# A change to a kernel

A Trainium2 kernel in raw Bass. Each change is traced through the code before it is run; then its result is given, and at the end why.

## The inputs

From the reference program:

~~~python
D_MODEL = 1024
BATCH = 1
SEQ = 128
DEPTH = 2
DEC_BATCH = 1
DEC_SEQ = 256
PAST_LEN = 128
GRID_W = 64
HEAD_DIM = 64
NA_HEADS = 4
NA_WIN_H = 8
NA_WIN_W = 16
MLA_HEADS = 6
MLA_Q_RANK = 256
MLA_KV_RANK = 128
MLA_NOPE_DIM = 64
MLA_ROPE_DIM = 32
MLA_V_DIM = 64
MLA_QK_DIM = MLA_NOPE_DIM + MLA_ROPE_DIM
SWA_HEADS = 6
SWA_KV_HEADS = 2
SWA_WINDOW = 128
ROPE_BASE = 10000.0
Q_BLOCK = 128
N_EXPERTS = 16
N_EXPERT_GROUPS = 4
EXPERTS_PER_GROUP = N_EXPERTS // N_EXPERT_GROUPS
TOP_K = 2
D_EXPERT = 512
RMS_EPS = 1e-6
N_MOD = 6
NA_IN = 3 * NA_HEADS * HEAD_DIM
MLA_IN = MLA_Q_RANK + MLA_KV_RANK + MLA_ROPE_DIM
SWA_IN = (SWA_HEADS + 2 * SWA_KV_HEADS) * HEAD_DIM
IN_WIDTH = NA_IN + MLA_IN + SWA_IN
MIX_WIDTH = NA_HEADS * HEAD_DIM + MLA_HEADS * MLA_V_DIM + SWA_HEADS * HEAD_DIM
kernel_name = "hybrid_prefix_flow_trunk_step"
~~~

The reference program's inputs, by name, type and shape:

~~~text
x_prompt: float32 [1, 128, 1024]
x_sample: float32 [1, 256, 1024]
c: float32 [1, 1024]
cache_na_k: float32 [1, 2, 128, 4, 64]
cache_na_v: float32 [1, 2, 128, 4, 64]
cache_mla_ckv: float32 [1, 2, 128, 128]
cache_mla_kpe: float32 [1, 2, 128, 32]
cache_swa_k: float32 [1, 2, 128, 2, 64]
cache_swa_v: float32 [1, 2, 128, 2, 64]
c_ctx: float32 [1024]
w_ada: float32 [2, 1024, 6144]
b_ada: float32 [2, 6144]
g_attn: float32 [2, 1024]
w_in: float32 [2, 1024, 1824]
g_mla_q: float32 [2, 256]
w_mla_qb: float32 [2, 256, 576]
g_mla_kv: float32 [2, 128]
w_mla_kvb: float32 [2, 128, 768]
na_rpb: float32 [2, 4, 15, 31]
swa_sink: float32 [2, 6]
w_out: float32 [2, 1024, 1024]
g_ffn: float32 [2, 1024]
w_router: float32 [1024, 16]
b_router: float32 [16]
w_gate: float32 [2, 16, 1024, 512]
w_up: float32 [2, 16, 1024, 512]
w_down: float32 [2, 16, 512, 1024]
g_final: float32 [1024]
~~~

## The kernel

This version passes the check below. Parts that the changes do not touch are left out, as marked.

~~~python
from contextlib import ExitStack
import numpy as np
import concourse.bass as bass
from concourse import mybir
F32 = mybir.dt.float32
F32R = mybir.dt.float32r
BF16 = mybir.dt.bfloat16
I32 = mybir.dt.int32
ALU = mybir.AluOpType
ACT = mybir.ActivationFunctionType
AX = mybir.AxisListType
P = 128
D = 1024
KT = D // P
DEPTH = 2
TP = 128
TS = 256
T = TP + TS
NT = T // P
# ... lines 20 to 22 left out
HD = 64
NAH, NWH, NWW = 4, 8, 16
# ... lines 25 to 28 left out
NE, NG, EPG, TOPK = 16, 4, 4, 2
DE = 512
EPS = 1e-6
# ... lines 32 to 45 left out
ADA_FIRST = [(0, c) for c in range(4)]
ADA_ATT = [(0, c) for c in range(4, 10)] + [(1, c) for c in range(4)]
ADA_ROUTE = [[(0, 10), (0, 11), (1, 8), (1, 9)], [(1, 10), (1, 11)]]
ADA_BETWEEN = [(1, c) for c in range(4, 8)]
ADA_ALL = ADA_FIRST + ADA_ATT + ADA_ROUTE[0] + ADA_BETWEEN + ADA_ROUTE[1]
# ... lines 51 to 111 left out
    put("before", np.tile((e[None, :] < e[:, None]).astype(np.float32).reshape(1, 16), (P, 1)))
    put("tokid", i[:, None] + P * np.arange(NT)[None, :] - BIG)
    return c
def ada_jobs(chunks):
    rows, turned = [f"A{x}{c}" for x, c in chunks], [f"B{x}{c}" for x, c in chunks]
    return [rows[0]] + [j for pair in zip(rows[1:] + [None], turned) for j in pair if j]
def ada_in_step(i):
    if i % 2 or i // 2 > len(ADA_ATT):
        return []
    k = i // 2
    return [f"A{x}{c}" for x, c in ADA_ATT[k:k + 1]] + ([f"B{x}{c}" for x, c in ADA_ATT[k - 1:k]] if k else [])
BETWEEN = [f"{kind}{x}{c}" for kind, i in zip("AAABBBAB", (0, 1, 2, 0, 1, 2, 3, 3)) for x, c in [ADA_BETWEEN[i]]]
BETWEEN_LAST, BETWEEN_ROWS, BETWEEN_SUMS, BETWEEN_SPREAD, BETWEEN_FIRST = (BETWEEN[:4], BETWEEN[4:5], BETWEEN[5:6], BETWEEN[6:7],
                                                                          BETWEEN[7:])
# ... lines 126 to 132 stand in the diff
        for i in range(NS + LAG_PV):
            if i < NS:
                n.append(f"S{i}")
            n += ENTRY.get(i, [])
            if l == 0:
                n += ada_in_step(i)
            if 0 <= i - LAG_T < NS:
# ... lines 140 to 146 stand in the diff
        order += rows if l else ([(1, j) for j in BETWEEN_LAST] + rows[:2] + [(1, j) for j in BETWEEN_ROWS] + rows[2:] +
                                 [(1, j) for j in BETWEEN_SUMS])
    order += ["nfb"] + [f"fo{t}{h}" for h in range(2) for t in range(NT)]
    at, signalled, busy, where = 0, [0] * NB, [None] * NB, {}
    for j in order:
        wide = j[1] in PAIRED if type(j) is tuple else False
# ... lines 153 to 156 left out
        before = {busy[k] for k in taken if busy[k] is not None}
# ... lines 158 to 176 left out
def norm_no(l, which):
    return 2 * l + which
def squares_before(l, which):
    return (PIECES + KT) * l + PIECES * which
def roots_before(l, which):
    return 4 * l + 3 * which
def build(nc, A, C_dram, O):
    with ExitStack() as ctx:
        def sb(name, shape, dt=F32):
            return ctx.enter_context(nc.sbuf_tensor(name, shape, dt))
# ... lines 187 to 190 left out
        def sem(name):
            return ctx.enter_context(nc.semaphore(name))
        ring, ring_r = zip(*(both(f"ring{i}", [P, CW]) for i in range(SLOTS)))
        cst = sb("cst", [P, KEPT_W])
        zT = sb("zT", [P, KT, T])
        hT = sb("hT", [P, KT, T])
        vT = sb("vT", [P, 2, P])
        modT = sb("modT", [P, DEPTH, 48, 2])
        gain = sb("gain", [P, 2, KT, 2])
        sil = sb("sil", [P, 3, 16])
        sil32 = sb("sil32", [P, KT, 32])
        arow = sb("arow", [P, 512])
        identb = sb("identb", [P, P], BF16)
        swab = sb("swab", [P, 2 * TS], BF16)
        sinks = sb("sinks", [P, DEPTH, SH])
        ns = sb("ns", [P, 6, NT])
        st = sb("st", [P, 4, 6, 2])
        nsink = sb("nsink", [P, DEPTH, 3, 2])
        wr = sb("wr", [P, KT, NE])
        brt = sb("brt", [P, NE])
        cnt = sb("cnt", [P, 4])
        cnti = sb("cnti", [P, 2], I32)
        idxg = sb("idxg", [P, NE], I32)
# ... lines 214 to 219 stand in the diff
        work, work_r = both("work", [P, WORK])
        at = [0]
        def carve(n, base=None, src=work):
            if base is not None:
                at[0] = base
            a = at[0]
            at[0] += n
            assert at[0] <= WORK, at[0]
            return src[:, a:a + n]
        def c3(v, a):
            return v.rearrange("p (a b) -> p a b", a=a)
        xrows = c3(carve(NT * D, 0), NT)
# ... lines 232 to 257 left out
        cq = c3(carve(2 * T, pr_at), 2)
        ropet = c3(carve(2 * TS), 2)
        ckvT = carve(TK)
        bpad = carve(TW)
        swq_sw, swk_sw = hT[:, 3:6, 0:TS], arow[:, 0:TS]
        rows_o = hT[:, 6:8, :].rearrange("p a b -> p (a b)")[:, 0:4 * P + RD]
        grow = c3(carve(2 * D, 0), 2)
        xs_hi, xs_lo = (c3(carve(D, src=work_r), KT) for _ in range(2))
        ysb = c3(carve(2 * D), 2)
        sa = carve(DE)
        aT_hi, aT_lo = (c3(carve(DE, src=work_r), 4) for _ in range(2))
        yl_at = at[0]
# ... lines 270 to 276 stand in the diff
        cmp2 = carve(192).rearrange("p (g j i) -> p g j i", j=4, i=4)
        assert at[0] <= 6 * D
        hrow = [grow[:, 0, :], grow[:, 1, :], carve(D, 6 * D)]
        rlog = carve(T)
        yl = carve(2 * NT * D, yl_at).rearrange("p (t k d) -> p t k d", t=NT, k=2)
# ... lines 282 to 285 left out
        hscr = nc.dram_tensor("hscr", [T, D], F32, kind="Internal").ap()
        yscr = nc.dram_tensor("yscr", [TOPK * T, D], F32, kind="Internal").ap()
        bscr = nc.dram_tensor("bscr", [DEPTH * NAH * DRS, GW * TW], F32, kind="Internal").ap()
        bmscr = nc.dram_tensor("bmscr", [P, DEPTH, 2 * NAH * TS], F32, kind="Internal").ap()
        every_bank = ctx.enter_context(nc.psum_tensor("bank", [P, 8, 512], F32))
# ... lines 291 to 296 stand in the diff
        s_vec = sem("s_vec")
        s_swaf = sem("s_swaf")
        s_x = [sem(f"s_x{i}") for i in range(3)]
        s_chainv = sem("s_chainv")
# ... lines 301 to 303 left out
        s_sil = sem("s_sil")
        s_mod = sem("s_mod")
# ... lines 306 to 308 left out
        s_root = sem("s_root")
        s_xn = sem("s_xn")
        s_hv = sem("s_hv")
        s_ha = sem("s_ha")
        s_cache = sem("s_cache")
        s_lat = sem("s_lat")
        s_bs = sem("s_bs")
# ... lines 316 to 328 left out
        s_max = sem("s_max")
        s_snk = sem("s_snk")
        s_nrm = sem("s_nrm")
        s_pv = sem("s_pv")
# ... lines 333 to 338 stand in the diff
        s_cnt = sem("s_cnt")
        s_oneh = sem("s_oneh")
        s_slotp = sem("s_slotp")
        s_slot = sem("s_slot")
# ... lines 343 to 364 left out
        s_gf = {(l, p): [sem(f"s_g_{l}{p}{i}") for i in range(2)] for l in range(DEPTH) for p in range(1, PASSES)}
        s_scf = {(l, p): [sem(f"s_sc_{l}{p}{i}") for i in range(2)] for l in range(DEPTH) for p in range(1, PASSES)}
# ... lines 367 to 380 left out
        def fill_begin(j):
            for b, n in JOB[j][2]:
                nc.tensor.wait_ge(s_evac[b], n)
            return bank(j)
        def filled(j, ins):
            ins.then_inc(s_fill[JOB[j][0]], 1)
        def is_filled(eng, j):
            eng.wait_ge(s_fill[JOB[j][0]], JOB[j][1] + 1)
        def take(eng, j):
            is_filled(eng, j)
            return bank(j)
        def evac(j, ins):
            ins.then_inc(s_evac[JOB[j][0]], 1)
        def read_out(eng, j):
            eng.wait_ge(s_evac[JOB[j][0]], JOB[j][1] + 1)
        class Chain:
            def __init__(self, eng, s):
                self.eng, self.s, self.n = eng, s, 0
            def __call__(self, ins):
                self.n += 1
                ins.then_inc(self.s, 1)
# ... lines 402 to 411 left out
        def sel(cond):
            return slice(TP, T) if cond == 0 else slice(0, TP)
# ... lines 414 to 451 left out
        def _(sp):
# ... lines 453 to 566 left out
            sp.wait_ge(s_store, 16 * 6 * DEPTH)
        @block.tensor
        def _(pe):
            mm = nc.tensor.matmul
            turn_ = nc.tensor.transpose
            def turn4(j, src):
                b = fill_begin(j)
                for k in range(4):
                    last = turn_(b[:, k * P:(k + 1) * P], src(k), ident)
                filled(j, last)
            def piece_sums(l, t, h):
                pe.wait_ge(s_sq, squares_before(l, 0) + 2 * t + h + 1)
                for k in range(4 * h, 4 * h + 4):
                    last = mm(bN[:, t:t + 1], hT[:, k, t * P:(t + 1) * P], ones[:, 0:1], start=(k == 0), stop=(k == KT - 1))
                if (t, h) == (NT - 1, 1):
                    last.then_inc(s_sum, 1)
            def sums_of_added(l):
                pe.wait_ge(s_sqadd, (KT - 1) * (l + 1))
# ... lines 585 to 592 stand in the diff
                    for k in range(nk):
                        last = mm(b[:, t:t + 1], sq[:, k, t * P:(t + 1) * P], ones[:, 0:1], start=(k == 0), stop=(k == nk - 1))
                filled(j, last)
            def spread(j, n):
                pe.wait_ge(s_root, n)
                b = fill_begin(j)
                for t in range(NT):
                    last = mm(b[:, t * P:(t + 1) * P], ns[:, 1, t:t + 1].to_broadcast([P, P]), ident, start=True, stop=True)
                filled(j, last)
            pe.wait_ge(s_const, 16)
            pe.wait_ge(s_vec, 16 * 8)
            b = fill_begin("vecA")
            filled("vecA", turn_(b[:, 0:P], vecs[:, 0, :], ident))
            b = fill_begin("vecB")
            filled("vecB", turn_(b[:, 0:30], vecs[0:30, 1, :], ident[0:30, 0:30]))
            for t in range(NT):
                pe.wait_ge(s_x[t], 16)
                for h in range(2):
                    turn4(f"x{t}{h}", lambda k: xrows[:, t, (4 * h + k) * P:(4 * h + k + 1) * P])
# ... lines 612 to 618 stand in the diff
                    if kind == "A":
                        w = arrived(pe, l, ("ada", x, c)).rearrange("p (k n) -> p k n", k=KT)
                        b = fill_begin((l, j))
                        for k in range(KT):
                            last = mm(b[32 * (k % 4):32 * (k % 4) + 32, :], sil32[:, k, :], w[:, k, :], start=(k < 4), stop=(k >= 4),
                                      skip_group_check=True)
                    else:
                        read_out(pe, (l, f"A{x}{c}"))
                        b = fill_begin((l, j))
                        for k in range(4):
# ... lines 629 to 639 stand in the diff
                    b = fill_begin((l, name))
# ... lines 641 to 653 stand in the diff
                for t in range(NT):
                    proj_rows(f"nav{t}", w, 0, NAH * HD, t)
                w = arrived(pe, l, ("in", 2))[:, 0:KT * 416].rearrange("p (k n) -> p k n", k=KT)
                proj("ckv", w, 0, KR)
                proj("kpe", w, KR - ND, QKD)
                proj("swk", w, KR + RD, P)
# ... lines 660 to 664 left out
                proj("naq0", w, 0, P)
# ... lines 666 to 726 left out
                def scores(i):
# ... lines 728 to 745 left out
                    if t > 0 and g == "swa":
                        for s in range(2):
                            last = mm(b[:, s, 0:TS], identb[:], swab[:, (t - 1) * TS:t * TS], start=False, stop=True,
                                      skip_group_check=True)
# ... lines 750 to 758 left out
                def values(i):
# ... lines 760 to 767 left out
                    for k, c in enumerate(chunks):
                        for s, h in enumerate(hs):
                            o = bO[i // 3 % 2][64 * s:64 * s + 64, t * P:(t + 1) * P]
                            v = (vna[:, c, h * HD:(h + 1) * HD] if g == "na" else mv[:, c, h * VD:(h + 1) * VD] if g == "mla"
                                 else swv[:, c, s * HD:(s + 1) * HD])
                            last = mm(o, v, pt[i % 2][:, s, k * P:(k + 1) * P], start=(k == 0), stop=(k == len(chunks) - 1))
                    last.then_inc(s_pv, 1)
                for i in range(NS + LAG_PV):
                    if i < NS:
                        scores(i)
                    entry(i)
                    for j in ada_in_step(i) if l == 0 else []:
                        ada(j)
                    if 0 <= i - LAG_T < NS:
# ... lines 782 to 815 stand in the diff
                pe.wait_ge(s_mask, l + 1)
                m = rw[:, 4, :].rearrange("p (t e) -> p t e", t=NT)
                b = fill_begin((l, "rank"))
                for t in range(NT):
                    for t2 in range(t):
                        mm(b[:, t * NE:(t + 1) * NE], ones, m[:, t2, :], start=(t2 == 0), stop=False)
                    last = mm(b[:, t * NE:(t + 1) * NE], cv("tri"), m[:, t, :], start=(t == 0), stop=True)
                filled((l, "rank"), last)
                for t in range(NT):
                    last = mm(banks[7][:, 0:NE], ones, m[:, t, :], start=(t == 0), stop=(t == NT - 1))
                last.then_inc(s_counted, 1)
                for j in route[5:]:
                    ada(j)
                for bk in range(NB):
                    pe.wait_ge(s_evac[bk], sum(JOB[j][0] == bk for j in LIST[:LIST.index((l, "y00") if l else (1, BETWEEN[0]))]))
# ... lines 831 to 912 left out
                for t in range(NT):
                    pe.wait_ge(s_ysum, l * NT + t + 1)
                    for h in range(2):
                        turn4((l, f"y{t}{h}"), lambda k: yl[:, t, 0, (4 * h + k) * P:(4 * h + k + 1) * P])
# ... lines 917 to 919 left out
                    for j in BETWEEN_ROWS if (l, t) == (0, 0) else []:
                        ada(j, 1)
                for h in range(2):
                    piece_sums(l + 1, NT - 1, h)
                for j in BETWEEN_SUMS if l == 0 else []:
                    ada(j, 1)
            spread("nfb", roots_before(DEPTH, 0) + 1)
            for h in range(2):
                if h == 0:
                    pe.wait_ge(s_hv, 4 * norm_no(DEPTH, 0) + 1)
                else:
                    read_out(pe, "nfb")
                for t in range(NT):
                    turn4(f"fo{t}{h}", lambda k: hT[:, 4 * h + k, t * P:(t + 1) * P])
        @block.scalar
        def _(act):
            A_ = nc.scalar.activation
            act.wait_ge(s_silx, 1)
            A_(sil[:, 1, :], sil[:, 0, :], ACT.Exp, scale=-1.0).then_inc(s_silx, 1)
            def copy(j, dst, n, rows=slice(0, P), scale=1.0):
                b = take(act, j)
                src = b[rows, 0:n]
                if len(dst.shape) == 3:
                    src = src.rearrange("p (a b) -> p a b", a=dst.shape[1])
                evac(j, A_(dst, src, ACT.Copy, scale=scale))
            for t in range(NT):
                copy(f"x{t}1", zT[:, 4:8, t * P:(t + 1) * P], 512)
            def piece_squares(written):
                for t in range(NT):
                    for h in range(2):
                        read_out(act, written(t, h))
                        x = slice(4 * h, 4 * h + 4), slice(t * P, (t + 1) * P)
                        A_(hT[:, x[0], x[1]], zT[:, x[0], x[1]], ACT.Square).then_inc(s_sq, 1)
            def squares_behind_out(l):
                for n in range(KT):
                    read_out(act, (l, f"op{n}"))
# ... lines 956 to 969 stand in the diff
                    if before >= 0:
                        x = ADA_ALL[before]
                        is_filled(act, (ADA_LAYER[x], "B{}{}".format(*x)))
                    copy((l, j), arow[:], 512)
            for l in range(DEPTH):
                route = ada_jobs(ADA_ROUTE[l])
# ... lines 976 to 982 stand in the diff
                    copy((l, f"nav{t}"), vna[:, t, :], NAH * HD)
                copy((l, "kpe"), kpeT[0:QKD, 0:T], T, rows=slice(0, QKD))
                for t in range(NT):
                    copy((l, f"swv{t}"), swv[:, t, :], P)
                for i in range(2):
                    copy((l, f"naq{i}"), qna[:, i, :], T, scale=SCALE)
                for i in range(2):
                    copy((l, f"nak{i}"), kna[:, i, 0:T], T)
                def swapped_halves(dst, src):
                    half = HD // 2
# ... lines 993 to 1024 left out
                def exps(i):
# ... lines 1026 to 1041 left out
                    for s in range(2):
                        ins = A_(pr[(2 * i + s) % 6][:, 0:n], b[:, s], ACT.Exp, bias=st[:, r, 0, s:s + 1],
                                 accum_out=st[:, r, 1, s:s + 1])
                    evac((l, f"S{i}"), ins)
                    if pair >= 5:
                        A_(st[:, r, 3, :], st[:, r, 2, :], ACT.Exp).then_inc(s_snk, 1)
                def turned(i):
# ... lines 1049 to 1051 left out
                    take(act, (l, f"T{i}"))
                    evac((l, f"T{i}"), A_(pt[i % 2][:, :, 0:n], two_banks((l, f"T{i}"), n), ACT.Copy))
                for i in range(NS + LAG_T):
# ... lines 1055 to 1057 left out
                        exps(i)
                    for j in pieces:
                        ada_row(l, j)
                    if i >= LAG_T:
# ... lines 1062 to 1076 stand in the diff
                    read_out(act, (l, f"hr{t}1"))
                    act.dma_start(hscr[t * P:(t + 1) * P, :], hrow[t]).then_inc(s_hscr, 16)
                for j in route[3:]:
                    ada_row(l, j)
                def experts(p):
                    n = PASSES * l + p
                    def upper(e, kind, slot, i=0, use=0):
# ... lines 1084 to 1089 left out
                        A_(w_hi[:, slot % 2, :], ring[slot][:], ACT.Copy).then_inc(s_hi, 1)
                    def tokens_upper(e):
# ... lines 1092 to 1094 left out
                        A_(xs_hi[:, 4:8, :], bX[1][:].rearrange("p (k s) -> p k s", k=4), ACT.Copy).then_inc(s_xh, 1)
                    def silu(e):
                        act.wait_ge(s_gd, n * NE + e + 1)
                        wait(act, s_at, n * NE + e)
                        A_(sa, bG[:], ACT.Silu).then_inc(s_sg, 1)
                    def turned_upper(e):
                        act.wait_ge(s_at, n * NE + e + 1)
                        wait(act, s_y, n * NE + e)
                        A_(aT_hi, bA[:].rearrange("p (k s) -> p k s", k=4), ACT.Copy).then_inc(s_ah, 1)
                    def rows_out(e, par, stored):
# ... lines 1105 to 1107 left out
                        A_(ysb[:, par, 512:1024], bY[1][:], ACT.Copy).then_inc(s_ys, 1)
# ... lines 1109 to 1158 left out
        def _(v):
            tt, ts, stt, tc = (nc.vector.tensor_tensor, nc.vector.tensor_scalar, nc.vector.scalar_tensor_tensor,
# ... lines 1161 to 1175 left out
            tt(sil32[:, :, 0:2].rearrange("p k c -> p c k"), sil[:, 0, :].rearrange("p (c k) -> p c k", c=2),
               sil[:, 1, :].rearrange("p (c k) -> p c k", c=2), ALU.mult).then_inc(s_sil, 1)
# ... lines 1178 to 1182 left out
            def rsqrt(j, nfeat):
                if j in JOB:
                    b = take(v, j)
                else:
                    v.wait_ge(s_sum, norm_no(*j) + 1)
                    b = bN
                x, y, t1, t2, xh = ns[:, 0, :], ns[:, 1, :], ns[:, 2, :], ns[:, 3, :], ns[:, 5, :]
                ins = ts(x, b[:, 0:NT], 1.0 / nfeat, EPS, ALU.mult, ALU.add)
# ... lines 1191 to 1198 left out
                for i in range(3):
                    chain(tt(t1, y, y, ALU.mult))
                    chain(tt(t2, t1, xh, ALU.mult))
                    ins = stt(y, t2, 1.5, y, ALU.add, ALU.mult)
                    if i < 2:
                        chain(ins)
                ins.then_inc(s_root, 1)
            def ada(l, j):
                if j[0] == "B":
                    x, c = int(j[1]), int(j[2:])
                    b = take(v, (l, j))
                    mod = modT[:, x, 4 * c:4 * c + 4, :]
                    partial = b[:].rearrange("p (j g r) -> p j r g", j=4, g=4)[:, :, 0:2, :]
                    evac((l, j), nc.vector.tensor_reduce(mod, partial, AX.X, ALU.add))
                    read_out(v, (l, j))
                    tt(mod, mod, vT[:, 0, x * 48 + 4 * c:x * 48 + 4 * c + 4].unsqueeze(2).to_broadcast([P, 4, 2]), ALU.add)\
                        .then_inc(s_mod, 1)
            def gains(l, which):
# ... lines 1217 to 1231 stand in the diff
                        evac(j, ins)
                        read_out(v, j)
                    elif k % 2 == 0:
                        ins.then_inc(s_xn, 1)
# ... lines 1236 to 1242 stand in the diff
                    ins = stt(hT[:, k, :], zT[:, k, :], vT[:, 1, 16 + k:17 + k], b[:, 0:T], ALU.mult, ALU.mult)
                    if k == KT // 2 - 1:
                        ins.then_inc(s_hv, 1)
                evac(j, ins)
            for l in range(DEPTH):
                route = ada_jobs(ADA_ROUTE[l])
# ... lines 1249 to 1259 stand in the diff
                    evac((l, f"cq{i}"), ins)
                    for j in BETWEEN_FIRST if l and i == 0 else []:
                        ada(l, j)
                read_out(v, (l, "cq1"))
                tt(sqm[:, 0:2, :], cq, cq, ALU.mult).then_inc(s_sqm, 1)
                b = take(v, (l, "ckv"))
                evac((l, "ckv"), tc(ckvT[:, 0:T], b[:, 0:T]))
                read_out(v, (l, "ckv"))
                tt(sqm[:, 2, :], ckvT[:, 0:T], ckvT[:, 0:T], ALU.mult).then_inc(s_sqm, 1)
                b = take(v, (l, "swk"))
                evac((l, "swk"), tc(swk[:, 0:T], b[:, 0:T]))
# ... lines 1271 to 1273 left out
                for i in range(2):
                    ins = stt(cq[:, i, :], cq[:, i, :], vT[:, 1, 24 + 2 * l + i:25 + 2 * l + i], b[:, 0:T], ALU.mult, ALU.mult)
# ... lines 1276 to 1307 left out
                if l == 0:
                    v.wait_ge(s_bs, 16 * 4)
                    for l2 in range(DEPTH):
                        ts(nsink[:, l2].rearrange("p j s -> p s j"), sinks[:, l2].rearrange("p (s j) -> p s j", s=2), -1.0, None, ALU.mult)
                def top(i):
# ... lines 1313 to 1320 left out
                    ins = nc.vector.tensor_reduce(st[:, r, 0, :], b, AX.X, ALU.max, negate=True)
                    if pair >= 5:
                        chain(ins)
                        chain(tt(st[:, r, 0, :], st[:, r, 0, :], nsink[:, l, pair - 5, :], ALU.min))
                        ins = tt(st[:, r, 2, :], st[:, r, 0, :], nsink[:, l, pair - 5, :], ALU.subtract)
                    ins.then_inc(s_max, 1)
                def norm(i):
# ... lines 1328 to 1337 left out
                    for s in range(2):
                        x = pr[(2 * i + s) % 6][:, 0:n]
                        ts(x, x, st[:, r, 4, s:s + 1], None, ALU.mult).then_inc(s_nrm, 1)
                def out(nth):
# ... lines 1342 to 1345 left out
                    tc(hT[:, pair, :], bO[nth % 2][:, 0:T]).then_inc(s_o, 1)
                for i in range(NS + LAG_PV + 1):
# ... lines 1348 to 1351 left out
                    for j in ada_in_step(i) if l == 0 else []:
                        ada(l, j)
                    if i >= LAG_PV + 1 and (i - LAG_PV - 1) % 3 == 2:
                        out((i - LAG_PV - 1) // 3)
                def add_squares(n):
                    v.wait_ge(s_sq, squares_before(l, 1) + n + 1)
# ... lines 1358 to 1363 stand in the diff
                        x = zT[:, n, sel(cond)]
                        ins = stt(x, b[:, sel(cond)], modT[:, l, 16 + n, cond:cond + 1], x, ALU.mult, ALU.add)
                    evac((l, f"op{n}"), ins)
# ... lines 1367 to 1379 stand in the diff
                def te(x):
                    return x.rearrange("p (t e) -> p t e", t=NT)
                def spread4(x, which):
                    y = g4(x)
                    return (y.unsqueeze(2) if which == "i" else y.unsqueeze(3)).to_broadcast([P, y.shape[1], EPG, EPG])
                before = cv("before").rearrange("p (j i) -> p j i", j=EPG)
                def beaten(x, dst, n):
                    c1, c2 = cmp1[:, 0:n], cmp2[:, 0:n]
                    chain(tt(c1, spread4(x, "i"), spread4(x, "j"), ALU.is_equal))
                    chain(tt(c1, c1, before.unsqueeze(1).to_broadcast([P, n, EPG, EPG]), ALU.mult))
# ... lines 1390 to 1400 stand in the diff
                chain(tt(te(R[3]), te(R[2]), brt[:].unsqueeze(1).to_broadcast([P, NT, NE]), ALU.add))
                beaten(R[3], R[5], NT * NG)
                chain(ts(R[5], R[5], TOPK - 0.5, None, ALU.is_lt))
                chain(tt(R[6], R[3], R[5], ALU.mult))
                chain(nc.vector.tensor_reduce(R[7][:, 0:NT * NG], g4(R[6]), AX.X, ALU.add))
                beaten(R[7][:, 0:NT * NG], R[8][:, 0:NT * NG], NT)
                chain(ts(R[8][:, 0:NT * NG], R[8][:, 0:NT * NG], 0.5, None, ALU.is_lt))
                tt(g4(R[4]), g4(R[5]), R[8][:, 0:NT * NG].unsqueeze(2).to_broadcast([P, NT * NG, EPG]), ALU.mult)\
                    .then_inc(s_mask, 1)
                for j in route[3:5]:
                    ada(l, j)
# ... lines 1412 to 1429 left out
                def experts(p):
                    n = PASSES * l + p
                    if p:
                        ts(rank, rank, -float(P), None, ALU.add).then_inc(s_rest, 1)
# ... lines 1434 to 1439 left out
                    def slots(q):
# ... lines 1441 to 1445 left out
                        nc.vector.tensor_reduce(gsl[:, c], sl[:, :, 2:4], AX.X, ALU.add).then_inc(s_slot, 1)
                    for q in range(NG):
                        if q >= 2:
                            slots(q - 2)
                        for t in range(NT):
                            ins = tt(onehot[:, q % 2, t], cv("iota").unsqueeze(1).to_broadcast([P, EPG, P]),
                                     rk[:, t, q * EPG:(q + 1) * EPG].unsqueeze(2).to_broadcast([P, EPG, P]), ALU.is_equal)
                        ins.then_inc(s_oneh, 1)
                    slots(NG - 2)
                    def rest(e, kind, slot):
                        m = chunk_no(l, p, e, kind)
                        v.wait_ge(s_hi, m + 1)
                        tt(ring_r[slot][:], ring[slot][:], w_hi[:, slot % 2, :].bitcast(F32), ALU.subtract).then_inc(s_lo, 1)
                    def tokens_rest(e):
                        v.wait_ge(s_xh, n * NE + e + 1)
                        for h in range(2):
                            ins = tt(xs_lo[:, 4 * h:4 * h + 4, :], bX[h][:].rearrange("p (k s) -> p k s", k=4),
                                     xs_hi[:, 4 * h:4 * h + 4, :].bitcast(F32), ALU.subtract)
                        ins.then_inc(s_xs, 1)
                    def activate(e, par):
# ... lines 1466 to 1469 left out
                        stt(sa, bU[:], gcol[:, par:par + 1], sa, ALU.mult, ALU.mult).then_inc(s_a, 1)
                    def turned_rest(e):
                        v.wait_ge(s_ah, n * NE + e + 1)
                        tt(aT_lo, bA[:].rearrange("p (k s) -> p k s", k=4), aT_hi.bitcast(F32), ALU.subtract).then_inc(s_as, 1)
# ... lines 1474 to 1515 left out
                def add_rows(t):
                    v.wait_ge(s_yl[t], 16 * (l + 1))
                    tt(yl[:, t, 0, :], yl[:, t, 0, :], yl[:, t, 1, :], ALU.add).then_inc(s_ysum, 1)
# ... lines 1519 to 1521 left out
                for t in range(NT):
                    cond = 1 if t == 0 else 0
                    for h in range(2):
# ... lines 1525 to 1529 left out
                        for k in range(4):
                            x = zT[:, 4 * h + k, t * P:(t + 1) * P]
                            ins = stt(x, b[:, k * P:(k + 1) * P], modT[:, l, 40 + 4 * h + k, cond:cond + 1], x, ALU.mult, ALU.add)
# ... lines 1533 to 1540 left out
        def _(g):
# ... lines 1542 to 1545 left out
            for l in range(DEPTH):
                g.dma_start(sinks[:, l, :], A["swa_sink"][l:l + 1, :].to_broadcast([P, SH])).then_inc(s_bs, 16)
            g.dma_start(brt[:], A["b_router"].rearrange("(o e) -> o e", o=1).to_broadcast([P, NE])).then_inc(s_bs, 16)
            g.dma_start(wr[:], A["w_router"].rearrange("(k p) e -> p k e", p=P)).then_inc(s_bs, 16)
            for i in range(DEPTH * NAH):
                g.dma_start(bpad[DRS * i:DRS * (i + 1), GW - NWW:GW + NWW - 1],
                            A["na_rpb"][i // NAH, i % NAH, NWH - GR:NWH + GR - 1, :]).then_inc(s_bp, 16)
            g.wait_ge(s_bp, 16 * DEPTH * NAH)
            def masked_bias(l):
# ... lines 1555 to 1560 left out
                g.wait_ge(s_bmd, 16 * GR * NAH * (l + 1))
# ... lines 1562 to 1567 left out
            for l in range(DEPTH):
# ... lines 1569 to 1585 left out
                read_out(g, (l, "cache2"))
                g.dma_start(bm.rearrange("p h n -> p (h n)"), bmscr[:, l, :]).then_inc(s_bm, 16)
                g.wait_ge(s_kr, l + 1)
                nc.gpsimd.tensor_copy(mk[ND:QKD, :, :], kpeT[ND:QKD, :].unsqueeze(1).to_broadcast([RD, MH, TK])).then_inc(s_kpr, 1)
                read_out(g, (l, "rows2"))
                for name, src in (("new_na_k", rows_o[:, 0:2 * P]), ("new_mla_ckv", rows_o[:, 2 * P:3 * P]),
                                  ("new_swa_k", rows_o[:, 3 * P:4 * P]), ("new_mla_kpe", rows_o[:, 4 * P:4 * P + RD]),
                                  ("new_na_v", vna[:, 0, :]), ("new_swa_v", swv[:, 0, :])):
                    dst = O[name][0, l]
                    if len(dst.shape) == 3:
                        dst = dst.rearrange("t h d -> t (h d)")
# ... lines 1597 to 1604 stand in the diff
                def experts(p):
                    n = PASSES * l + p
                    for e in range(-2, NE + 2):
                        if e + 2 < NE:
# ... lines 1609 to 1651 left out
~~~

## The check

Each version is built for the chip and then run in the instruction-level simulator with its race detector on. The run must end, and the outputs must be finite and agree with the reference within bounds. A version can fail by a data race, a semaphore race, a deadlock, NaN or inf, wrong values, a read of memory that it has not written, or a refusal by the build. The simulator fills memory that was never written with NaN and refuses most reads of bytes that still belong to an earlier tile.

## Change 1, to the kernel above

~~~diff
--- before.py
+++ after.py
@@ -126,7 +126,7 @@
 def job_order():
     order = ["vecA", "vecB"] + [f"x{t}{h}" for t in range(NT) for h in range(2)]
     for l in range(DEPTH):
-        n = (ada_jobs(ADA_FIRST) if l == 0 else []) + ["n1b"] + (BETWEEN_SPREAD if l else [])
+        n = ["n1b"] + (BETWEEN_SPREAD if l else ada_jobs(ADA_FIRST))
         n += ["cq0"] + (BETWEEN_FIRST if l else []) + ["cq1"] + [f"nav{t}" for t in range(NT)] + ["ckv", "kpe", "swk"] + [f"swv{t}" for t in range(NT)]
         n += ["nqc", "naq0", "nkc", "naq1", "nqb", "nak0", "nkb", "nak1", "rkp", "swq0", "cache1", "cache2", "swq1", "swq2"]
         n += ["mq0", "mq1", "mq2", "mq3", "rm0", "mq4", "mq5", "rm1", "mk0", "mk1", "rm2", "mk2", "mk3", "mk4", "mk5"]
@@ -140,7 +140,7 @@
                 n.append(f"T{i - LAG_T}")
         n += [f"op{k}" for k in range(KT)]
         r = ada_jobs(ADA_ROUTE[l])
-        n += r[0:3] + ["n2b", "router", "hr00", "routerT"] + [f"hr{t}{h}" for t in range(NT) for h in range(2)][1:]
+        n += r[0:2] + ["routerT"] + r[2:3] + ["n2b"] + [f"hr{t}{h}" for t in range(NT) for h in range(2)]
         n += r[3:5] + ["rank"] + r[5:]
         order += [(l, j) for j in n]
         rows = [(l, f"y{t}{h}") for t in range(NT) for h in range(2)]
@@ -214,6 +214,7 @@
         idxs = sb("idxs", [P, NE], I32)
         gsl = sb("gsl", [P, NE])
         gcol = sb("gcol", [P, 2])
+        rbias = sb("rbias", [P, 2])
         wqb = sb("wqb", [P, 2, MH * QKD])
         wkvb = sb("wkvb", [P, MH * (ND + VD)])
         WORK = 16384
@@ -270,7 +271,8 @@
         w_hi = c3(carve(2 * CW, src=work_r), 2)
         vals = carve(NT * NE * 4, src=work_r).rearrange("p (t e c) -> p t e c", t=NT, e=NE)
         rank = carve(NT * NE)
-        wr32 = c3(carve(KT * 32), KT)
+        wz = carve(KT * 2 * 32, 2 * D).rearrange("p (k c e) -> p k c e", k=KT, c=2)
+        wb = c3(carve(KT * 32), KT)
         onehot = carve(2 * NT * EPG * P, 2 * D, work_r).rearrange("p (b t e s) -> p b t e s", b=2, t=NT, e=EPG)
         rw = c3(carve(12 * 48), 12)
         cmp1 = carve(192).rearrange("p (g j i) -> p g j i", j=4, i=4)
@@ -291,6 +293,7 @@
         banks = [every_bank[:, b, :] for b in range(8)]
         bO = banks[6:8]
         bN = banks[7]
+        bR = banks[6]
         bX, bG, bU, bA, bY = banks[0:2], banks[2], banks[3], banks[4], banks[5:7]
         bS = (bA, bG, bU, bY[0])
         s_const = sem("s_const")
@@ -333,6 +336,10 @@
         s_o = sem("s_o")
         s_hscr = sem("s_hscr")
         s_wr = sem("s_wr")
+        s_wz = sem("s_wz")
+        s_router = sem("s_router")
+        s_rlog = sem("s_rlog")
+        s_logit = sem("s_logit")
         s_rexp = sem("s_rexp")
         s_mask = sem("s_mask")
         s_counted = sem("s_counted")
@@ -585,8 +592,8 @@
                 for t in range(NT):
                     last = mm(bN[:, t:t + 1], sq_sum[:, t * P:(t + 1) * P], ones[:, 0:1], start=True, stop=True)
                 last.then_inc(s_sum, 1)
-            def h_ready(l, which, k):
-                pe.wait_ge((s_ha, s_hv)[k % 2], 4 * norm_no(l, which) + k // 2 + 1)
+            def h_ready(l, k):
+                pe.wait_ge((s_ha, s_hv)[k % 2], ((4 + KT) * l, 4 * l)[k % 2] + k // 2 + 1)
             def sums(j, sq, nk):
                 b = fill_begin(j)
                 for t in range(NT):
@@ -612,7 +619,6 @@
             for t in range(NT):
                 for h in range(2):
                     piece_sums(0, t, h)
-            pe.wait_ge(s_sil, 1)
             for l in range(DEPTH):
                 def ada(j, l=l):
                     kind, x, c = j[0], int(j[1]), int(j[2:])
@@ -629,11 +635,11 @@
                             last = turn_(b[:, k * P:(k + 1) * P], arow[:, k * P:(k + 1) * P], ident)
                     filled((l, j), last)
                 route = ada_jobs(ADA_ROUTE[l])
-                def proj(name, w, c, m, first_after=None):
+                def proj(name, w, c, m, paced=False):
                     b = fill_begin((l, name))
                     for k in range(KT):
-                        if first_after is not None:
-                            h_ready(l, first_after, k)
+                        if paced:
+                            h_ready(l, k)
                         last = mm(b[0:m, 0:T], w[:, k, c:c + m], hT[:, k, :], start=(k == 0), stop=(k == KT - 1))
                     filled((l, name), last)
                 def proj_rows(name, w, c, m, t):
@@ -641,13 +647,13 @@
                     for k in range(KT):
                         last = mm(b[:, 0:m], hT[:, k, t * P:(t + 1) * P], w[:, k, c:c + m], start=(k == 0), stop=(k == KT - 1))
                     filled((l, name), last)
-                for j in ada_jobs(ADA_FIRST) if l == 0 else []:
-                    ada(j)
                 spread((l, "n1b"), roots_before(l, 0) + 1)
-                for j in BETWEEN_SPREAD if l else []:
+                if l == 0:
+                    pe.wait_ge(s_sil, 1)
+                for j in BETWEEN_SPREAD if l else ada_jobs(ADA_FIRST):
                     ada(j)
                 w = arrived(pe, l, ("in", 1)).rearrange("p (k n) -> p k n", k=KT)
-                proj("cq0", w, NAH * HD, P, first_after=0)
+                proj("cq0", w, NAH * HD, P, paced=True)
                 for j in BETWEEN_FIRST if l else []:
                     ada(j)
                 proj("cq1", w, NAH * HD + P, P)
@@ -782,34 +788,46 @@
                         turn(i - LAG_T)
                     if i >= LAG_PV:
                         values(i - LAG_PV)
+                def router_part(k):
+                    read_out(pe, (l, f"op{k}"))
+                    for cond in range(2):
+                        c = sel(cond)
+                        last = mm(bR[32 * (k % 4):32 * (k % 4) + 32, c], wz[:, k, cond, :], zT[:, k, c], start=(k < 4), stop=(k >= 4),
+                                  skip_group_check=True)
+                    return last
                 pe.wait_ge(s_o, 8 * (l + 1))
                 for n in range(KT):
                     if n % 4 == 0:
                         w = arrived(pe, l, ("out", n // 4)).rearrange("p (k n) -> p k n", k=KT)
                     proj(f"op{n}", w, (n % 4) * P, P)
+                    if n == 0:
+                        if l == 0:
+                            pe.wait_ge(s_bs, 16 * 4)
+                        pe.wait_ge(s_wr, 3 * (l + 1))
+                        for k in range(KT):
+                            last = mm(bR[32 * (k % 4):32 * (k % 4) + 32, T:T + 2], wb[:, k, :], modT[:, l, 24 + k, :], start=(k < 4),
+                                      stop=(k >= 4), skip_group_check=True)
+                        last.then_inc(s_router, 1)
+                        pe.wait_ge(s_wz, l + 1)
+                    else:
+                        router_part(n - 1)
                 for j in route[0:1]:
                     ada(j)
+                router_part(KT - 1).then_inc(s_router, 1)
                 sums_of_added(l)
-                for j in route[1:3]:
+                for j in route[1:2]:
                     ada(j)
-                spread((l, "n2b"), roots_before(l, 1) + 1)
-                if l == 0:
-                    pe.wait_ge(s_bs, 16 * 4)
-                pe.wait_ge(s_wr, 2 * (l + 1))
-                b = fill_begin((l, "router"))
-                for k in range(KT):
-                    h_ready(l, 1, k)
-                    last = mm(b[32 * (k % 4):32 * (k % 4) + 32, 0:T], wr32[:, k, :], hT[:, k, :], start=(k < 4), stop=(k >= 4),
-                              skip_group_check=True)
-                filled((l, "router"), last)
-                turn4((l, "hr00"), lambda k: hT[:, k, 0:P])
-                read_out(pe, (l, "router"))
+                pe.wait_ge(s_rlog, l + 1)
                 b = fill_begin((l, "routerT"))
                 for t in range(NT):
                     last = turn_(b[:, t * P:(t + 1) * P], rlog[:, t * P:(t + 1) * P], ident)
                 filled((l, "routerT"), last)
-                for i in range(1, 2 * NT):
+                for j in route[2:3]:
+                    ada(j)
+                spread((l, "n2b"), roots_before(l, 1) + 1)
+                for i in range(2 * NT):
                     t, h = divmod(i, 2)
+                    pe.wait_ge(s_ha, (4 + KT) * l + 4 + 4 * (h + 1))
                     turn4((l, f"hr{t}{h}"), lambda k: hT[:, 4 * h + k, t * P:(t + 1) * P])
                 for j in route[3:5]:
                     ada(j)
@@ -956,14 +974,23 @@
                     if n >= 3:
                         act.wait_ge(s_sqadd, (KT - 1) * l + n - 2)
                     A_(sq_new[n % 2] if n else sq_sum, zT[:, n, :], ACT.Square).then_inc(s_sq, 1)
-            def modulate(l, which):
+            def modulate_block(l, which, k):
+                for cond in range(2):
+                    x = hT[:, k, sel(cond)]
+                    last = A_(x, x, ACT.Identity, bias=modT[:, l, 24 * which + k, cond:cond + 1],
+                              scale=gain[:, which, k, cond:cond + 1])
+                last.then_inc(s_ha, 1)
+            def modulate_even(l):
                 for k in range(0, KT, 2):
-                    act.wait_ge(s_xn, 4 * norm_no(l, which) + k // 2 + 1)
-                    for cond in range(2):
-                        x = hT[:, k, sel(cond)]
-                        last = A_(x, x, ACT.Identity, bias=modT[:, l, 24 * which + k, cond:cond + 1],
-                                  scale=gain[:, which, k, cond:cond + 1])
-                    last.then_inc(s_ha, 1)
+                    act.wait_ge(s_xn, (4 + KT - 1) * l + k // 2 + 1)
+                    modulate_block(l, 0, k)
+            def modulate_all(l):
+                for k in range(KT):
+                    if k < KT - 1:
+                        act.wait_ge(s_xn, (4 + KT - 1) * l + 4 + k + 1)
+                    else:
+                        read_out(act, (l, "n2b"))
+                    modulate_block(l, 1, k)
             def ada_row(l, j):
                 if j[0] == "A":
                     before = ADA_ALL.index((int(j[1]), int(j[2:]))) - 1
@@ -976,7 +1003,7 @@
                 piece_squares(lambda t, h: f"x{t}{h}" if l == 0 else (l - 1, f"y{t}{h}"))
                 for j in ada_jobs(ADA_FIRST) if l == 0 else []:
                     ada_row(l, j)
-                modulate(l, 0)
+                modulate_even(l)
                 for j in BETWEEN_SPREAD if l else []:
                     ada_row(l, j)
                 for t in range(NT):
@@ -1062,15 +1089,22 @@
                         turned(i - LAG_T)
                     if i < NS and not pieces:
                         exps(i)
+                act.wait_ge(s_router, 2 * l + 1)
+                A_(rbias[:], bR[:, T:T + 2], ACT.Copy)
                 squares_behind_out(l)
-                for j in route[0:3]:
+                for j in route[0:1]:
                     ada_row(l, j)
-                modulate(l, 1)
                 if l + 1 < DEPTH:
                     act.wait_ge(s_bmw, 16 * (l + 2))
-                copy((l, "router"), rlog, T)
-                read_out(act, (l, "routerT"))
+                act.wait_ge(s_router, 2 * l + 2)
+                for cond in range(2):
+                    last = A_(rlog[:, sel(cond)], bR[:, sel(cond)], ACT.Identity, bias=rbias[:, cond:cond + 1])
+                last.then_inc(s_rlog, 1)
+                for j in route[1:3]:
+                    ada_row(l, j)
+                act.wait_ge(s_logit, l + 1)
                 A_(rw[:, 0, :], rw[:, 0, :], ACT.Exp, scale=-1.0).then_inc(s_rexp, 1)
+                modulate_all(l)
                 for t in range(NT):
                     copy((l, f"hr{t}0"), hrow[t][:, 0:512], 512)
                     copy((l, f"hr{t}1"), hrow[t][:, 512:1024], 512)
@@ -1217,15 +1251,27 @@
                 a = 96 + 16 * which + l * KT
                 g = vT[:, 0, a:a + KT].unsqueeze(2).to_broadcast([P, KT, 2])
                 chain(ts(gain[:, which], modT[:, l, 24 * which + 8:24 * which + 16, :], 1.0, None, ALU.add))
-                chain(tt(gain[:, which], gain[:, which], g, ALU.mult))
+                return tt(gain[:, which], gain[:, which], g, ALU.mult)
+            def modulate(l, which, k):
+                for cond in range(2):
+                    x = hT[:, k, sel(cond)]
+                    ins = ts(x, x, gain[:, which, k, cond:cond + 1], modT[:, l, 24 * which + k, cond:cond + 1],
+                             ALU.mult, ALU.add)
+                ins.then_inc(s_hv, 1)
+            def normalise_first(j):
+                b = take(v, j)
+                for k in range(KT):
+                    ins = tt(hT[:, k, :], zT[:, k, :], b[:, 0:T], ALU.mult)
+                evac(j, ins)
+            def normalise_second(j):
+                b = take(v, j)
+                for k in range(KT):
+                    ins = tt(hT[:, k, :], zT[:, k, :], b[:, 0:T], ALU.mult)
+                    if k < KT - 1:
+                        ins.then_inc(s_xn, 1)
+                evac(j, ins)
             def normalise(j, l, which):
                 b = take(v, j)
-                def modulate(k):
-                    for cond in range(2):
-                        x = hT[:, k, sel(cond)]
-                        ins = ts(x, x, gain[:, which, k, cond:cond + 1], modT[:, l, 24 * which + k, cond:cond + 1],
-                                 ALU.mult, ALU.add)
-                    ins.then_inc(s_hv, 1)
                 for k in range(KT):
                     ins = tt(hT[:, k, :], zT[:, k, :], b[:, 0:T], ALU.mult)
                     if k == KT - 1:
@@ -1236,7 +1282,7 @@
                     else:
                         chain(ins)
                     if k % 2:
-                        modulate(k)
+                        modulate(l, which, k)
             def normalise_last(j):
                 b = take(v, j)
                 for k in range(KT):
@@ -1249,11 +1295,20 @@
                 rsqrt((l, 0), D)
                 for j in BETWEEN_SUMS if l else []:
                     ada(l, j)
-                for j in ada_jobs(ADA_FIRST) if l == 0 else []:
-                    ada(l, j)
-                v.wait_ge(s_mod, len(ADA_FIRST if l == 0 else ADA_FIRST + ADA_ATT))
-                gains(l, 0)
-                normalise((l, "n1b"), l, 0)
+                if l == 0:
+                    normalise_first((l, "n1b"))
+                    for j in ada_jobs(ADA_FIRST):
+                        ada(l, j)
+                    v.wait_ge(s_mod, len(ADA_FIRST))
+                    gains(l, 0).then_inc(s_xn, 4)
+                    v.wait_ge(s_xn, 4)
+                    read_out(v, (l, "n1b"))
+                    for k in range(1, KT, 2):
+                        modulate(l, 0, k)
+                else:
+                    v.wait_ge(s_mod, len(ADA_FIRST + ADA_ATT))
+                    chain(gains(l, 0))
+                    normalise((l, "n1b"), l, 0)
                 for i in range(2):
                     b = take(v, (l, f"cq{i}"))
                     ins = tc(cq[:, i, :], b[:, 0:T])
@@ -1358,6 +1413,12 @@
                     if n > 1:
                         v.wait_ge(s_sqadd, (KT - 1) * l + n - 1)
                     tt(sq_sum, sq_sum, sq_new[n % 2], ALU.add).then_inc(s_sqadd, 1)
+                v.wait_ge(s_mod, ADA_ALL.index((0, 9) if l == 0 else (1, 7)) + 1)
+                chain(gains(l, 1))
+                v.wait_ge(s_bs, 16 * 4)
+                for cond in range(2):
+                    ins = tt(wz[:, :, cond, 0:NE], wr[:], gain[:, 1, :, cond].unsqueeze(2).to_broadcast([P, KT, NE]), ALU.mult)
+                ins.then_inc(s_wz, 1)
                 for n in range(KT):
                     b = take(v, (l, f"op{n}"))
                     for cond in range(2):
@@ -1367,13 +1428,8 @@
                     if n > 1:
                         add_squares(n - 1)
                 read_out(v, (l, "op7"))
-                v.wait_ge(s_mod, ADA_ALL.index((0, 9) if l == 0 else (1, 7)) + 1)
-                gains(l, 1)
                 add_squares(KT - 1)
                 rsqrt((l, 1), D)
-                for j in route[0:3]:
-                    ada(l, j)
-                normalise((l, "n2b"), l, 1)
                 R = [rw[:, i, :] for i in range(12)]
                 def g4(x):
                     return x.rearrange("p (g e) -> p g e", e=EPG)
@@ -1390,11 +1446,21 @@
                     chain(tt(c2, spread4(x, "i"), spread4(x, "j"), ALU.is_gt))
                     chain(tt(c1, c1, c2, ALU.add))
                     chain(nc.vector.tensor_reduce(g4(dst), c1, AX.X, ALU.add))
+                for j in route[0:2]:
+                    ada(l, j)
                 b = take(v, (l, "routerT"))
                 if l + 1 < DEPTH:
                     v.wait_ge(s_bmw, 16 * (l + 2))
+                both_parts = rw[:, 10:12, :].rearrange("p a n -> p (a n)").rearrange("p (t r) -> p t r", t=NT)
                 evac((l, "routerT"), nc.vector.tensor_reduce(
-                    te(R[0]), b[:, 0:T].rearrange("p (t g r) -> p t r g", t=NT, g=4)[:, :, 0:NE, :], AX.X, ALU.add))
+                    both_parts, b[:, 0:T].rearrange("p (t g r) -> p t r g", t=NT, g=4), AX.X, ALU.add))
+                read_out(v, (l, "routerT"))
+                v.wait_ge(s_root, roots_before(l, 1) + 1)
+                chain(tt(te(R[0]), both_parts[:, :, 0:NE], ns[:, 1, :].unsqueeze(2).to_broadcast([P, NT, NE]), ALU.mult))
+                tt(te(R[0]), te(R[0]), both_parts[:, :, NE:2 * NE], ALU.add).then_inc(s_logit, 1)
+                for j in route[2:3]:
+                    ada(l, j)
+                normalise_second((l, "n2b"))
                 v.wait_ge(s_rexp, l + 1)
                 chain(ts(R[1], R[0], 1.0, None, ALU.add))
                 chain(nc.vector.reciprocal(R[2], R[1]))
@@ -1597,8 +1663,9 @@
                     g.dma_start(dst, src).then_inc(s_store, 16)
                 g.wait_ge(s_bs, 16 * 4)
                 g.wait_ge(s_o, 8 * (l + 1))
-                nc.gpsimd.memset(wr32[:, :, NE:32], 0.0).then_inc(s_wr, 1)
-                nc.gpsimd.tensor_copy(wr32[:, :, 0:NE], wr[:]).then_inc(s_wr, 1)
+                nc.gpsimd.memset(wz[:, :, :, NE:32], 0.0).then_inc(s_wr, 1)
+                nc.gpsimd.memset(wb[:, :, 0:NE], 0.0).then_inc(s_wr, 1)
+                nc.gpsimd.tensor_copy(wb[:, :, NE:32], wr[:]).then_inc(s_wr, 1)
                 if l + 1 < DEPTH:
                     masked_bias(l + 1)
                 g.wait_ge(s_hscr, 16 * NT * (l + 1))
~~~

### Trace

1. The diff, hunk by hunk.
 - `job_order`: layer 0 puts `n1b` before the ada jobs. The `router` job goes, and `routerT` moves ahead of `n2b`.
 - New tiles are `rbias`, `wz` (512 columns at offset 2*D of `work`) and `wb` (256); `wr32` goes.
 - `bR` = bank 6. New semaphores are `s_wz`, `s_router`, `s_rlog`, `s_logit`.
 - PE: `h_ready` has new counts, and the `s_sil` wait moves. `router_part` is interleaved with the `op{n}` projections, bias matmuls go to `bR[:, T:T+2]`, and the `hr` jobs wait on `s_ha`.
 - ACT: `modulate` splits into `modulate_even` and `modulate_all`. `rbias` and `rlog` are read from `bR`, and `Exp` waits on `s_logit`.
 - DVE: `gains` returns its instruction, `modulate` takes `which` and `k`, and `normalise_first` and `normalise_second` are new. `wz` is built before the op loop, and the logits are scaled by `ns[:, 1]`.
 - GpSimd: two memsets and a copy, so `s_wr` gains 3 per layer.

2. Count of `s_xn`. Layer 0: `gains(l, 0).then_inc(s_xn, 4)` gives 4. `normalise_second` adds one for each `k < KT - 1`, which is 7, total 11. Layer 1 first norm: k = 0, 2, 4, 6 give 12 to 15, then 7 more reach 22. ACT waits in `modulate_even(0)` for 1 to 4 and in `modulate_all(0)` for 5 to 11. In layer 1 it waits for 11 + 1 to 11 + 4, then 11 + 4 + 1 to 22. Every threshold is reached, and k = 7 uses `read_out(act, (l, "n2b"))`. Closed.

3. Count of `s_ha`. `modulate_even` gives 4 and `modulate_all` gives 8, so 12 per layer. `h_ready` for even k waits on `(4 + KT) * l + k // 2 + 1`: 1 to 4, then 13 to 16. The `hr` jobs wait on 12l + 4 + 4 or 12l + 4 + 8: 8 and 12, then 20 and 24. These are consistent.

4. Count of `s_hv`. Only DVE's `modulate` and `normalise_last` increment it in the printed lines. Layer 0: `for k in range(1, KT, 2): modulate(l, 0, k)` gives 4. Layer 1: `normalise((l, "n1b"), l, 0)` modulates at odd k, giving 8. The second norm of each layer now calls `normalise_second`, which increments `s_xn` and never `s_hv`; the modulation is on ACT and increments `s_ha`. In `normalise_last`, `if k == KT // 2 - 1: ins.then_inc(s_hv, 1)` makes 9. `h_ready` agrees with this: odd k waits on 4l + k // 2 + 1, so 1 to 4, then 5 to 8.

5. Is every other wait on `s_hv` adapted? The end of the PE block reads `pe.wait_ge(s_hv, 4 * norm_no(DEPTH, 0) + 1)`. `norm_no(l, which)` still returns 2 * l + which, so `norm_no(2, 0)` is 4 and the threshold is 17. The old program ran four modulated norms with 4 increments each plus 1, exactly 17. The new one ends at 9. No hunk touches this line or `norm_no`. An increment in the omitted lines could not have existed without putting the old counts out of step: the old `h_ready` took 4 per norm with `normalise` as the source. Hence PE never passes this wait.

6. Consequence. The wait is for h = 0, ahead of `turn4("fo00", ...)`. All six `fo` jobs stay unfilled, so whatever takes them and stores the final rows waits too. Nothing later raises `s_hv`, since DVE's last increment is in `normalise_last`. The run cannot end, whatever the schedule.

7. PSUM bits in `bR`. For k < 4 `router_part` issues two matmuls with `start=True` in the same quadrant 32*(k % 4): cond 0 on columns 128 to 383, then cond 1 on 0 to 127. The Trainium skill (PSUM page) says a first matmul clears the bits of the whole bank in the written quadrants. So cond 1's start clears the bits that cond 0 set. At k = 4, cond 0 with `start=False` finds clear bits and overwrites, so the products of k = 0 are lost for 256 tokens; likewise 1 to 3. That gives wrong logits, without an error, but it would only be judged if the outputs came to be compared.

8. Bank 6 between PE and ACT. `A_(rbias[:], bR[:, T:T+2], ACT.Copy)` follows `s_router` 2l + 1, while PE goes on to `router_part(0)`, which waits on `s_wz` and on DVE's evacuation of `op0`. Neither depends on the ACT copy. The columns are disjoint (384 to 385 against 0 to 383), but the Trainium skill counts the same bank and quadrant as a collision. Between them lie the eight matmuls of `op1`, each of 384 columns, while ACT reads two columns as soon as it is signalled. An overlap is therefore possible but unlikely; whether the detector flags it unordered is not settled by these lines.

9. `wz` and `wb`. GpSimd zeroes `wz[..., NE:32]` and DVE writes 0 to NE after `s_bs`. PE waits on `s_wz` for the DVE half and on `s_wr` 3(l + 1) for the zeros and `wb`. All 32 columns have writers before the first read. For `rlog`, both conds cover 0 to T and `s_rlog` follows the second.

10. Order of `route` jobs. PE does A, then `router_part(7)`, the sums, B, then waits on `s_rlog`. ACT copies route 0 and then waits on `s_router` 2l + 2, which PE raises without needing ACT's B work. DVE takes `routerT` after route 0 and 1. No cycle appears, so the earlier phases proceed to the end of layer 1.

11. Weighing. The stale 17 against a final 9 is certain on every schedule and stops the run before the outputs can be compared. The lost partial sums are also certain but need a finished run to show; the bank 6 overlap is only possible. The forecast is a hang in PE at the final norm's wait on `s_hv`.

Verdict before the run: it deadlocks (chance of passing: 3 in 100).

### Result

The version failed with a data race.

~~~text
PsumBankConflict: PSUM bank conflict (core 0): PE WRITE(bank) and the earlier Activation READ(bank) both use PSUM bank 6, partitions 0-31, and nothing orders them: the earlier instruction is Activation instruction #158 and engine PE is only synchronized with Activation instructions through #157.
Prior Instruction I-7541 : ACT Activation wait:S[s_router]>=1 out=[dt.float32@rbias_set:[[2, 128], [1, 2]]] in=[dt.float32@bank_set+3456:[[4096, 128], [1, 2]], 0, 1, 0] func=ActivationFunctionType.Copy 
Current Instruction I-1709 :  PE Matmult wait:S[s_evac2]>=31 out=[dt.float32@bank_set+3200:[[4096, 32], [1, 256]]] in=[dt.float32@zT_set+128:[[3072, 128], [1, 256]], dt.float32@work_set+2048:[[16384, 128], [1, 32]]] start_tensor_calc=True stop_tensor_calc=False tile_size=(128, 32) tile_position=(0, 0) 
~~~

## Trying a fix

Step 8's overlap: Activation #158 reads `bR[:, T:T+2]` (offset 3456); PE, synchronized through #157, writes offset 3200 in `router_part(0)`. PE must wait for that copy. `s_rlog` can carry it, counting two per layer. The faults of steps 5 and 7 are mended too.

~~~diff
--- before.py
+++ after.py
@@ -793,5 +793,5 @@
                     for cond in range(2):
                         c = sel(cond)
-                        last = mm(bR[32 * (k % 4):32 * (k % 4) + 32, c], wz[:, k, cond, :], zT[:, k, c], start=(k < 4), stop=(k >= 4),
+                        last = mm(bR[32 * (k % 4):32 * (k % 4) + 32, c], wz[:, k, cond, :], zT[:, k, c], start=(k < 4 and cond == 0), stop=(k >= 4),
                                   skip_group_check=True)
                     return last
@@ -810,4 +810,5 @@
                         last.then_inc(s_router, 1)
                         pe.wait_ge(s_wz, l + 1)
+                        pe.wait_ge(s_rlog, 2 * l + 1)
                     else:
                         router_part(n - 1)
@@ -818,5 +819,5 @@
                 for j in route[1:2]:
                     ada(j)
-                pe.wait_ge(s_rlog, l + 1)
+                pe.wait_ge(s_rlog, 2 * l + 2)
                 b = fill_begin((l, "routerT"))
                 for t in range(NT):
@@ -945,5 +946,5 @@
             for h in range(2):
                 if h == 0:
-                    pe.wait_ge(s_hv, 4 * norm_no(DEPTH, 0) + 1)
+                    pe.wait_ge(s_hv, 4 * DEPTH + 1)
                 else:
                     read_out(pe, "nfb")
@@ -1091,5 +1092,5 @@
                         exps(i)
                 act.wait_ge(s_router, 2 * l + 1)
-                A_(rbias[:], bR[:, T:T + 2], ACT.Copy)
+                A_(rbias[:], bR[:, T:T + 2], ACT.Copy).then_inc(s_rlog, 1)
                 squares_behind_out(l)
                 for j in route[0:1]:
@@ -1098,4 +1099,5 @@
                     act.wait_ge(s_bmw, 16 * (l + 2))
                 act.wait_ge(s_router, 2 * l + 2)
+                act.wait_ge(s_rlog, 2 * l + 1)
                 for cond in range(2):
                     last = A_(rlog[:, sel(cond)], bR[:, sel(cond)], ACT.Identity, bias=rbias[:, cond:cond + 1])
~~~

PE now waits for the `rbias` copy before it writes bank 6 again, and ACT waits for it before using `rbias`. `s_rlog` reaches 2 and then 4, matching its waits. One start per quadrant keeps both conds' sums, and `s_hv` ends at 9, as awaited. ACT needs nothing from `op1` for the copy, so no cycle arises. The remaining risk is the early writes of `wz` and `rlog` over bytes of `work` whose other users are left out. Chance of passing: 74 in 100.

The patched version passed the check.

The run confirms that the patched program ends with outputs in bounds and no race reported; it was not run on a chip. The patch cures the fault: `s_rlog` orders the `rbias` read before PE's next write to that bank. Its wait also holds back `op1`'s projection, which does not write `bR`; placed just before `router_part(0)`, it would keep that overlap. ACT's own wait, the `start` term and the `s_hv` count were not tested alone.

## Why change 1 failed

Two engines that use one PSUM bank in the same 32-partition quadrant need an order between them, whatever the columns; the message names bank 6 and partitions 0-31, and the Trainium skill's PSUM page goes by bank and quadrant. A wait orders a compute instruction's read only if what is waited for is raised by the read, by a later compute instruction or drain of its engine, or by an instruction of any engine that is itself ordered after one of these by a wait or a drain. Before the change, the router's product was a job: `copy` raised `s_evac` and `fill_begin` waited for it.

On a chip (not run) an overlap raises `PSUM_COLLISION` and mostly returns wrong data. Eight matmuls of `op1` precede the write, so an overlap there is unlikely but nothing excludes it.

The trace in hindsight. Step 8 found the exact pair and left it at "possible but unlikely; whether the detector flags it unordered is not settled by these lines". It judged by likely timing. The check names a race detector, and step 8's own finding that neither PE wait depends on the copy already decided the matter.

Step 11 then ranked certainty on every schedule above order of occurrence. The pair occurs in layer 0, and the `s_hv` wait stands after both layers, so the race is met first. Step 10's "the earlier phases proceed to the end of layer 1" holds only as far as deadlocks go; the check stopped at the race in layer 0. Step 10 also calls the second route job B: `ada_jobs` puts the next chunk's A job at `route[1]` and the first B job at `route[2]`, which leaves its finding of no cycle unchanged.

Steps 4 to 6 count correctly: 9 increments against a threshold of 17. That hang is real by the code, but no run reached it; the patched version waits for `4 * DEPTH + 1`, which is 9. Step 7's lost sums also follow from the PSUM page, and no run showed them; the patched version avoids them with `start=(k < 4 and cond == 0)`.

To carry over. When a change lets ScalarE read a PSUM bank that TensorE goes on writing, look for an increment on that read, or on an instruction ordered after it, which TensorE waits for before the next write in the same quadrant; disjoint columns and intervening matmuls do not order the pair. Among several faults, place the unordered pair by where it occurs in the run.
